# A change to a kernel

A Trainium2 kernel in raw Bass. Each change is traced through the code before it is run; then its result is given, and at the end why.

## The inputs

From the reference program:

~~~python
D_MODEL = 2048
BATCH = 1
SEQ = 256
DEPTH = 1
DEC_BATCH = 8
DEC_SEQ = 8
PAST_LEN = 2048
PAGE_SIZE = 128
LRU_WIDTH = D_MODEL // 2
LRU_BLOCKS = 16
LRU_BLOCK = LRU_WIDTH // LRU_BLOCKS
LRU_C = 8.0
CONV_WIDTH = 4
DN_HEAD_DIM = 128
DN_HEADS = (D_MODEL // 2) // DN_HEAD_DIM
DN_DK = DN_HEAD_DIM
DN_DV = DN_HEAD_DIM
DN_QK = DN_HEADS * DN_DK
DN_VW = DN_HEADS * DN_DV
DN_CHUNK = 64
POOL_WIDTH = D_MODEL // 2
POOL_WINDOWS = (2, 4, 8, 16)
POOL_GROUPS = 4
POOL_GROUP = POOL_WIDTH // POOL_GROUPS
POOL_BUF = 15
D_FF = 4 * D_MODEL
EPS = 1e-6
IN_SPLITS = (LRU_WIDTH, LRU_WIDTH, DN_QK, DN_QK, DN_VW, DN_VW, DN_HEADS, DN_HEADS, POOL_WIDTH, D_MODEL, D_MODEL, D_MODEL)
D_IN = sum(IN_SPLITS)
kernel_name = 'hybrid_rglru_deltanet_pool_step'
~~~

The reference program's inputs, by name, type and shape:

~~~text
x_prompt: float32 [1, 256, 2048]
x_sample: float32 [8, 8, 2048]
state_lru_h: float32 [1, 8, 1024]
state_lru_conv: float32 [1, 8, 3, 1024]
state_dn_s: float32 [1, 8, 8, 128, 128]
state_dn_conv: float32 [1, 8, 3, 3072]
state_pool: float32 [1, 8, 15, 1024]
norm_mix: float32 [1, 2048]
w_in: float32 [1, 2048, 13328]
lru_conv_w: float32 [1, 4, 1024]
lru_conv_b: float32 [1, 1024]
lru_gate_a_w: float32 [1, 16, 64, 64]
lru_gate_a_b: float32 [1, 1024]
lru_gate_x_w: float32 [1, 16, 64, 64]
lru_gate_x_b: float32 [1, 1024]
lru_lambda: float32 [1, 1024]
dn_conv_w: float32 [1, 4, 3072]
dn_a_log: float32 [1, 8]
dn_dt_bias: float32 [1, 8]
dn_norm_w: float32 [1, 128]
pool_w: float32 [1, 4, 256, 256]
pool_scale: float32 [1, 1024]
w_br_lru: float32 [1, 1024, 2048]
w_br_dn: float32 [1, 1024, 2048]
w_br_pool: float32 [1, 1024, 2048]
w_out: float32 [1, 2048, 2048]
norm_mlp: float32 [1, 2048]
w_up: float32 [1, 2048, 8192]
w_down: float32 [1, 8192, 2048]
norm_final: float32 [2048]
~~~

## The kernel

This version passes the check below. Parts that the changes do not touch are left out, as marked.

~~~python
from contextlib import ExitStack
import numpy as np
import concourse.bass as bass
from concourse import mybir
ALU = mybir.AluOpType
ACT = mybir.ActivationFunctionType
F32 = mybir.dt.float32
F32R = mybir.dt.float32r
P = 128
D = 2048
NP, DB, DT = 256, 8, 8
NS = DB * DT
N = NP + NS
W = D // 2
FF = 4 * D
KD, KW = D // P, W // P
# ... lines 17 to 27 left out
C_MIX, C_MLP, C_FIN, C_CW = 0, KD, 2 * KD, 3 * KD
# ... lines 29 to 45 left out
class Chain:
    def __init__(self, eng, sem):
        self.eng, self.sem, self.n, self.loop = eng, sem, 0, None
    def link(self, ins):
        ins.then_inc(self.sem, 1)
        self.n += 1
        if self.loop is None:
            self.eng.wait_ge(self.sem, self.n)
        else:
            it, start, first, per = self.loop
            self.eng.wait_ge(self.sem, it * per + (self.n - first * per))
# ... lines 57 to 63 left out
def cols(t, index, width, lo=0, n=None, rows=P):
# ... lines 65 to 68 left out
def build(nc, A):
    with ExitStack() as ctx:
# ... lines 71 to 77 left out
        LO = nc.alloc_sbuf_tensor_at("lo", [P, RING * TILE], F32R, offset=at_raw)
        XH, XL = sb("x_hi", KD * N, F32R), sb("x_lo", KD * N, F32R)
        OH, OL = sb("o_hi", KW * N, F32R), sb("o_lo", KW * N, F32R)
        MG = sb("merged", KD * N)
        at_qkv = place[0]
        QKV = sb("qkv", 24 * N)
        SCR = sb("scratch", 24 * N)
        at_end = place[0]
        MH = nc.alloc_sbuf_tensor_at("merged_hi", [P, KD * N], F32R, offset=at_qkv + 4 * KD * N)
        ML = nc.alloc_sbuf_tensor_at("merged_lo", [P, KD * N], F32R, offset=at_qkv + 8 * KD * N)
        assert at_qkv + 12 * KD * N == at_end
        X2 = QKV[:, 0:KD * N]
        V0 = 16 * N
        PRM = sb("params", NPAR)
        R = sb("rms_scale", N)
# ... lines 93 to 99 left out
        ident, ones = sb("ident", P), sb("ones", P)
# ... lines 101 to 109 left out
        def scr(lo, n, rows=P):
# ... lines 111 to 116 left out
        SQ8, SQA = MG[:, 0:8 * N], MG[:, 0:2 * N]
        GQ = (G2, G2, G2, MG[:, 14 * N:16 * N])
# ... lines 119 to 144 left out
        T0, T1, T2 = RT[0], RT[1], scr(17 * N, N)
        SQB, TOK = QKV[:, 16 * N:18 * N], scr(18 * N, 5 * 4)
        tokens = ((P, 0), (P, P), (NS, 2 * P))
        MB = [ctx.enter_context(nc.psum_tensor(f"main{i}", [P, 512], F32)) for i in range(4)]
        AX = [ctx.enter_context(nc.psum_tensor(f"aux{i}", [P, 512], F32)) for i in range(4)]
        def sem(name):
            return ctx.enter_context(nc.semaphore(name))
        raw_full = [sem(f"raw_full{i}") for i in range(RING)]
        hi_ready = sem("hi_ready")
        lo_ready, tile_used, evacuated = sem("lo_ready"), sem("tile_used"), sem("evacuated")
        (const_loaded, conv_in_loaded, ones_ready, masks_ready, xhi_ready, xlo_ready, sq_used, var_ready, sqrt_ready) = map(sem, (
            "const_loaded", "conv_in_loaded", "ones_ready", "masks_ready", "xhi_ready", "xlo_ready", "sq_used", "var_ready",
            "sqrt_ready"))
        x_loaded = [sem(f"x_loaded{i}") for i in range(8)]
        sqx_ready, sqx_pool, sqx_sum = sem("x_squares"), sem("x_squares_pool"), sem("x_squares_sum")
        prefix_ready, tail_copied, conv_ready, th_ready, qkv_ready = map(sem, (
            "prefix_ready", "tail_copied", "conv_ready", "th_ready", "qkv_ready"))
        (row_a, row_b, row_c, row_d, row_e, row_f, row_g, row_psum, row_cols, row_beg, qk_sq) = map(sem, (
            "row_abs", "row_exp", "row_one_plus", "row_ln", "row_decay", "row_decay_exp", "row_gamma", "row_psum",
            "row_cols", "row_exp_cols", "qk_sq"))
        (gw_loaded, gates_psum, gate_tanh, la_ready, a_ready, m_ready, root_ready, h_ready, lho_copied,
         gsq_ready, gin_ready, gth_ready) = map(sem, (
            "gw_loaded", "gates_psum", "gate_tanh", "log_a_ready", "a_ready", "one_minus_a2", "root_ready",
            "h_ready", "lho_copied", "gelu_sq", "gelu_in", "gelu_tanh"))
        of_ready, ohi_ready, o_ready = sem("of_ready"), sem("ohi_ready"), sem("o_ready")
        gate_ready, merged_ready, mhi_ready, mlo_ready = map(sem, (
            "gate_ready", "merged_ready", "merged_hi_ready", "merged_lo_ready"))
        (rm_ready, bc_psum, dt_ready, dt_exp, dtm_ready, qg_ready, khat_ready, vt_ready, tok_psum, tok_scaled,
         lt_ready, xt_psum, x_ready, y_psum, y_ready, z_psum, uw_psum, w0_ready, s1_psum, s1_ready, ws_ready,
         w1_psum, w_ready, fin_psum, dn_done, ss_loaded, ss_stored) = map(sem, (
            "dn_rows", "dn_bcast_psum", "dn_decay_in", "dn_decay_exp", "dn_decay_masked", "dn_qg", "dn_khat",
            "dn_v_copied", "dn_tok_psum", "dn_tok_scaled", "dn_lt", "dn_xt_psum", "dn_x", "dn_y_psum", "dn_y",
            "dn_z_psum", "dn_uw_psum", "dn_w0", "dn_s1_psum", "dn_s1", "dn_ws", "dn_w1_psum", "dn_w", "dn_fin_psum",
            "dn_done", "dn_state_loaded", "dn_state_stored"))
        pool_loaded, pfx_ready, ptail_copied, d_ready, py_psum = map(sem, (
            "pool_loaded", "pool_prefix", "pool_tail", "pool_d", "pool_psum"))
        osq_ready, o_ss_psum, ro_ready, zm_ready, zb_psum, zr_tanh = map(sem, (
            "o_sq", "o_ss_psum", "o_scale_rows", "z_rows", "z_bcast", "z_tanh"))
        x2_loaded, sq2_ready, sq2_used, sq2_sum, xh2_ready, xg2_ready = map(sem, (
            "residual_loaded", "sq2_ready", "sq2_used", "sq2_sum", "xh2_ready", "xg2_ready"))
        hf_ready, hm_ready, out_ready = map(sem, ("relu2_hi", "relu2_lo", "out_ready"))
# ... lines 186 to 191 stand in the diff
        @block.sync
        def _(sp):
            def load_x(i):
                sp.dma_start(MG[:, 2 * i * N:2 * (i + 1) * N], A["x"][:, 2 * i * N:2 * (i + 1) * N]) \
                    .then_inc(x_loaded[i], 16)
            def load(n0, per, it, j, w, row, col):
                n = n0 + it * per + j
                slot = n % RING
                if n >= RING:
                    sp.wait_ge(tile_used, n + 1)
                rows = w[row:row + 512] if isinstance(row, int) else w[bass.ds(row, 512)]
                src = rows[:, col:col + 256] if isinstance(col, int) else rows[:, bass.ds(col, 256)]
                sp.dma_start(RAW[:, slot * TILE:(slot + 1) * TILE].rearrange("p (b c) -> p b c", b=4),
                             src.rearrange("(b p) c -> p b c", p=P)).then_inc(raw_full[slot], 16)
            def first(j):
                load(0, 8, 0, j, A["w_in"], j // 2 * 512, Q0 + j % 2 * 256)
            def qkv(it):
                for j in range(8):
                    load(QKV_N, 8, it, j, A["w_in"], j % 4 * 512, it * 512 + (Q0 + j // 4 * 256))
            def lru(it):
                for j in range(8):
                    load(LRU_N, 8, it, j, A["w_in"], j % 4 * 512, it * 256 + (XL0, GL0)[j // 4])
            def gated(it, n0, name):
                for s in range(2):
                    for j in range(4):
                        load(n0, 12, it, 6 * s + j, A["w_in"], j * 512, it * 512 + (G0[name] + s * 256))
                    for j in range(2):
                        load(n0, 12, it, 6 * s + 4 + j, A["w_back"], BACK[name] + j * 512, it * 512 + s * 256)
            load_x(0)
            first(0)
            load_x(1)
            first(1)
            for i in (2, 3):
                load_x(i)
            for j in (2, 3):
                first(j)
            for i in (4, 5, 6, 7):
                load_x(i)
            for j in (4, 5, 6, 7):
                first(j)
            for j in range(2):
                slot = (BA_N + j) % RING
                sp.wait_ge(tile_used, BA_N + j + 1)
                sp.dma_start(RAW[:, slot * TILE:(slot + 1) * TILE].rearrange("p (b c) -> p b c", b=8),
                             A["w_in"][j * 1024:(j + 1) * 1024, BA0:BA0 + P]
                             .rearrange("(b p) c -> p b c", p=P)).then_inc(raw_full[slot], 16)
            for it in range(1, 6):
                qkv(it)
            for it in range(0, 4):
                lru(it)
            for it in range(0, 4):
                gated(it, GPL_N, "lru")
            for j in range(16):
                load(POOL_N, 16, 0, j, A["w_in"], j % 4 * 512, U0 + j // 4 * 256)
            for it in range(0, 4):
                gated(it, GPP_N, "pool")
            for j in range(16):
                load(Z_N, 16, 0, j, A["w_in"], j % 4 * 512, Z0 + j // 4 * 256)
            for it in range(0, 4):
                gated(it, GPD_N, "dn")
            for it in range(0, 4):
                for j in range(8):
                    load(OUT_N, 8, it, j, A["w_back"], j % 4 * 512, it * 512 + j // 4 * 256)
            for it in range(8):
                for j in range(16):
                    load(MLP_N, 32, it, j, A["w_up"], j % 4 * 512, it * 1024 + j // 4 * 256)
# ... lines 258 to 265 stand in the diff
        @block.gpsimd
        def _(pool):
            ch = Chain(pool, pool_step)
            pool.memset(ones[:], 1.0).then_inc(ones_ready, 1)
            def select(t, pattern, base, mult, op=ALU.is_ge, fill=0.0):
                ch.link(pool.affine_select(out=t, in_=t, compare_op=op, fill=fill, base=base,
                                           pattern=pattern, channel_multiplier=mult))
            pool.memset(EONE[:], 0.0)
            pool.memset(PAD[0][:, 0:CW - 1], 0.0)
            pool.memset(PAD[1][:, 0:CW - 1], 0.0)
            pool.memset(ident[:], 0.0)
            pool.memset(MASKI[:], 1.0)
            pool.memset(LM[:], 1.0)
            pool.memset(M1T[:], 1.0)
            pool.memset(BM[:], 1.0)
            pool.memset(RS[:].bitcast(F32), 0.0)
            pool.memset(SELS[:].bitcast(F32), 0.0)
            pool.memset(ID2[:], 0.0)
            pool.memset(SEG, 1.0)
            pool.memset(SMALL[:, 0:2], 1.0)
            for g in range(GROUPS):
                pool.memset(RC[:, 16 * g:16 * (g + 1)], 1.0 / (2 << g))
            ch.link(pool.memset(F16[:], 0.0))
            pool.memset(EONE[:, 15:16], 1.0)
            ch.link(pool.memset(SELS[0:8, 0:P].bitcast(F32), 1.0))
            ch.link(pool.memset(SELS[32:40, 0:P].bitcast(F32), 1.0))
            for g in range(GROUPS):
                for t in range((2 << g) - 1):
                    pool.memset(RC[:, 16 * g + t:16 * g + t + 1], 1.0 / (t + 1))
            pool.memset(SEG[:, 0:NP:P], 0.0)
            pool.memset(SEG[:, NP:N:DT], 0.0)
            pool.memset(SMALL[0:HEADS, 0:1], float(P) ** -0.5)
            select(ident[:], [[-1, P]], 0, 1, ALU.not_equal, 1.0)
            select(SMALL[:, 1:2], [[0, 1]], -HEADS, 1)
            for c in range(2):
                select(MASKI[:, c * P:(c + 1) * P], [[1, P]], 0, -1)
            select(MASKI[:, NP:N], [[1, NS]], 0, -1)
            select(MASKI[:, NP:N], [[-DT, DB], [0, DT]], 0, 1)
            select(MASKI[:, NP:N], [[DT, DB], [0, DT]], DT - 1, -1)
            select(BM[:], [[-DT, DB]], 0, 1)
            select(BM[:], [[DT, DB]], DT - 1, -1)
# ... lines 307 to 336 left out
            for r in (0, 32):
# ... lines 338 to 340 left out
                ins = pool.tensor_tensor(ID2[r:r + 16, :], ident[r:r + 16, r:r + 8], ident[r:r + 16, r + 8:r + 16],
# ... lines 342 to 432 left out
            for g in range(GROUPS):
                if g:
                    pool.wait_ge(d_ready, g)
                    pool.wait_ge(ptail_copied, g)
                for m in range(2):
                    c = 2 * g + m
                    ins = pool.tensor_copy(samples[m][:, :, 0:PB],
                                           PI[:, c * 120:(c + 1) * 120].rearrange("p (b t) -> p b t", b=DB))
                ins.then_inc(pfx_ready, 1)
                pool.wait_ge(pfx_ready, g + 1)
                pool.wait_ge(evacuated, POOL_T + 2 * g + 2 + BANKS)
                for m in range(2):
                    c = 2 * g + m
                    pool.tensor_copy(PO[:, c * 135:c * 135 + PB], ups[:, m, NP:NP + PB])
                    ins = pool.tensor_copy(
                        PO[:, c * 135 + PB:(c + 1) * 135].rearrange("p (b t) -> p b t", b=DB),
                        samples[m][:, :, DT:DT + PB])
                ins.then_inc(ptail_copied, 1)
            pool.wait_ge(ptail_copied, GROUPS)
            pool.dma_start(A["pool_out"], PO).then_inc(out_stored, 16)
            pool.wait_ge(out_stored, 48)
            pool.wait_ge(o_ready, 8)
            rows(4)
            half(4)
            pool.wait_ge(ro_ready, 1)
            for s in range(4):
                if s:
                    pool.wait_ge(zb_psum, s)
                for m in range(2):
                    h = 2 * s + m
                    ins = pool.tensor_scalar(ZRM[m], RS[:, 0:N].bitcast(F32), ID2[:, h:h + 1], None, ALU.mult)
                ins.then_inc(zm_ready, 1)
            pool.wait_ge(o_ready, 12)
            pool.dma_start(X2, A["x"]).then_inc(x2_loaded, 16)
            pool.wait_ge(mlo_ready, 8)
            for n in (*range(1, 8), *range(9, 15)):
                pool.wait_ge(sq2_ready, n)
                if n > 1:
                    pool.wait_ge(sq2_used, n - 1)
                acc = SQA if n < 8 else SQB
                if n in (1, 9):
# ... lines 474 to 479 stand in the diff
            for j in range(tiles):
                split(n0, per, it, j)
                for step in after.get(j + 1, ()):
                    step()
        def walk_ahead(split, n0, per, it, tiles, after):
            split(n0, per, it, 0)
            for j in range(tiles):
                if j + 1 < tiles:
                    split(n0, per, it, j + 1)
                for step in after.get(j + 1, ()):
                    step()
        def lru_steps(step, it):
            return {pos: [lambda k=k: step(it, k) for k in ks]
                    for pos, ks in ((3, (0,)), (4, (1,)), (5, (2, 3)), (6, (4,)), (7, (5, 6, 7)))}
        def qkv_steps(rms, silu, rows):
            steps = {0: [rms], 1: [lambda: silu(0)], 4: [lambda: silu(1)]}
            for s in range(2, 11):
                steps[4 * s - 1] = [lambda s=s: silu(s)]
            for i, part in enumerate((0, 1, 6, 2, 4, 5)):
                steps[10 + 4 * i] = [lambda part=part: rows(part)]
            return steps
        def down_tile(d):
            return 16 + d // 2 * 4 + 2 + d % 2
        def dn_place(k, peeled):
            if peeled:
                after = (0, 6, 11, 14, 17, 21, 24, 28, 30, 33, 35, 38, 40, 43, 45, 48, 51, 54, 59)[k]
                return 5 + after // 8, after % 8
            if k < 6:
                return ((1, 7), (2, 5), (3, 7), (4, 2), (4, 5), (4, 7))[k]
            return (5 + (k - 6) // 2, (3, 7)[k % 2]) if k < 18 else (11, 6)
        def dn_steps(step, h, late):
            steps = {}
            for k in range(19):
                pos = dn_place(k, False)[0] + 4
                if (pos > 12) == late:
                    steps.setdefault(pos - 12 * late, []).append(lambda k=k: step(h, k))
            return steps
        @block.scalar
        def _(act):
            ch = Chain(act, act_step)
            act.dma_start(PRM[:], A["params"]).then_inc(const_loaded, 16)
            act.dma_start(LH0[:], A["lru_h0"]).then_inc(const_loaded, 16)
            def split(n0, per, it, j):
# ... lines 523 to 526 left out
                act.activation(HI[:, slot * TILE:(slot + 1) * TILE], RAW[:, slot * TILE:(slot + 1) * TILE],
                               ACT.Copy).then_inc(hi_ready, 1)
# ... lines 529 to 534 left out
            for g in range(4):
# ... lines 536 to 538 left out
                for k in range(4 * g, 4 * g + 4):
                    if k % 2 == 0:
                        act.wait_ge(x_loaded[k // 2], 16)
                    act.activation(XH[:, k * N:(k + 1) * N], MG[:, k * N:(k + 1) * N], ACT.Copy,
                                   scale=PRM[:, C_MIX + k:C_MIX + k + 1]).then_inc(xhi_ready, 1)
                split(0, 8, 0, 2 * g + 1)
                for i in (2 * g, 2 * g + 1):
                    act.activation(QKV[:, 2 * i * N:2 * (i + 1) * N], MG[:, 2 * i * N:2 * (i + 1) * N],
# ... lines 547 to 550 left out
            def row_scalars(part):
# ... lines 552 to 562 left out
                if part == 3:
                    act.wait_ge(row_cols, 1)
                    for c, n in enumerate((P, P, NS)):
# ... lines 566 to 586 left out
            def qk_squares(i):
                if i == 0:
                    act.wait_ge(qkv_ready, 8)
                    act.wait_ge(xlo_ready, KD)
# ... lines 591 to 595 left out
            def lru_step(it, k):
# ... lines 597 to 618 left out
                elif k == 5:
                    act.wait_ge(of_ready, it + 1)
                    act.activation(cols(OH, it, 2 * N), GL, ACT.Copy).then_inc(ohi_ready, 1)
# ... lines 622 to 632 left out
            def dn_step(h, k):
                if k == 0:
# ... lines 635 to 638 left out
                    act.activation(VT, cols(QKV, h, N, V0), ACT.Copy).then_inc(vt_ready, 1)
                elif k == 1:
                    act.wait_ge(tok_psum, h + 1)
                    for c, n in enumerate((P, P, NS)):
                        act.activation(VB[0:n, c * P:(c + 1) * P], AX[2][0:n, c * P:(c + 1) * P], ACT.Copy,
                                       scale=cols(COL, h, 1, c * 56 + 16, 1, n))
                    for c, n in enumerate((P, P, NS)):
                        act.activation(KBG[0:n, c * P:(c + 1) * P], AX[3][0:n, c * P:(c + 1) * P], ACT.Copy,
                                       scale=cols(COL, h, 1, c * 56 + 48, 1, n))
                    for c, n in enumerate((P, P, NS)):
                        ins = act.activation(KDC[0:n, c * P:(c + 1) * P], AX[3][0:n, c * P:(c + 1) * P], ACT.Copy,
                                             scale=cols(COL, h, 1, c * 56 + 40, 1, n))
                    ins.then_inc(tok_scaled, 1)
                elif k == 15:
                    act.wait_ge(uw_psum, h + 1)
                    act.activation(W0, AX[0][:, 0:P], ACT.Copy)
                    act.activation(U12[:, 0:P], AX[0][:, P:2 * P], ACT.Copy)
                    act.activation(U12[0:NS, P:2 * P], AX[0][0:NS, 2 * P:3 * P], ACT.Copy)
                    act.activation(COMB[:, P:N], AX[1][:, P:N], ACT.Copy, scale=-1.0).then_inc(w0_ready, 1)
                elif k == 16:
                    act.wait_ge(s1_psum, h + 1)
                    act.activation(S1, AX[2][:, 0:P], ACT.Copy).then_inc(s1_ready, 1)
# ... lines 661 to 673 left out
            def pool_hi(g):
                act.wait_ge(of_ready, 4 + g + 1)
                act.activation(OH[:, 2 * g * N:2 * (g + 1) * N], DD, ACT.Copy).then_inc(ohi_ready, 1)
# ... lines 677 to 683 left out
            def z_gate(s):
# ... lines 685 to 687 left out
                act.activation(OH[:, 2 * s * N:2 * (s + 1) * N], O1, ACT.Copy).then_inc(ohi_ready, 1)
            walk(split, Z_N, 16, 0, 16, {**late(3, GPP_T, 4), 4: [o_squares], 6: [lambda: root(3)],
                                         8: [lambda: z_gate(0)], 12: [lambda: z_gate(1)], 16: [lambda: z_gate(2)]})
            def merged_hi(strip):
                act.wait_ge(merged_ready, strip + 1)
                act.activation(cols(MH, strip, 2 * N), cols(MG, strip, 2 * N), ACT.Copy, scale=0.5) \
# ... lines 694 to 702 left out
            def residual(s):
                act.wait_ge(evacuated, s * 2 + (OUT_T + 2 + BANKS))
                if not isinstance(s, int) or s:
                    act.wait_ge(sq2_used, s)
                act.activation(GS[:], cols(X2, s, 2 * N), ACT.Square).then_inc(sq2_ready, 1)
                for m in range(2):
                    ins = act.activation(cols(XH, s, 2 * N, m * N, N), cols(X2, s, 2 * N, m * N, N), ACT.Copy,
                                         scale=cols(PRM, s, 2, C_MLP + m, 1))
                ins.then_inc(xh2_ready, 1)
            def out(it, after):
                walk(split, OUT_N, 8, it, 8, {**after, 8: [lambda: residual(it * 2)]})
            out(0, late_dn(3))
            for it in range(1, 4):
                out(it, {4: [lambda: residual(it * 2 - 1)]})
            def relu2(it, s):
                act.wait_ge(evacuated, it * 24 + (MLP_T + 2 * s + 2 + BANKS))
                if not isinstance(it, int) or it * 4 + s:
                    act.wait_ge(hm_ready, it * 4 + s)
                ch.link(act.activation(HF, GS[:], ACT.Square))
                act.activation(OH[:, 2 * s * N:2 * (s + 1) * N], HF, ACT.Copy).then_inc(hf_ready, 1)
            def mlp(it, after):
                ups_ = {8 + 4 * s: [lambda s=s: relu2(it, s)] for s in range(4)}
                walk(split, MLP_N, 32, it, 32, {**ups_, **after})
            def last_squares(d):
                act.wait_ge(evacuated, 7 * 24 + MLP_T + 8 + 2 * d + 2 + BANKS)
                act.wait_ge(sq2_used, 8 + d)
                act.activation(GS[:], X2[:, 2 * d * N:2 * (d + 1) * N], ACT.Square).then_inc(sq2_ready, 1)
                if d < 6:
                    for c in (2 * d, 2 * d + 1):
                        ins = act.activation(MG[:, c * N:(c + 1) * N], X2[:, c * N:(c + 1) * N], ACT.Copy,
                                             scale=PRM[:, C_FIN + c:C_FIN + c + 1])
                    ins.then_inc(gained, 1)
            mlp(0, {4: [lambda: residual(7)], 6: [lambda: root(4)]})
            for it in range(1, 7):
                mlp(it, {})
            mlp(7, {down_tile(d) + 4: [lambda d=d: last_squares(d)] for d in range(6)})
            last_squares(6)
            act.activation(TOK[:, 16:17], ones[:, 0:1], ACT.Sqrt)
            for m in range(2):
                act.wait_ge(evacuated, 7 * 24 + MLP_T + 8 + 2 * 7 + m + 1 + BANKS)
                if m == 0:
                    act.wait_ge(last_summed, 1)
                act.activation(GS[:, m * N:(m + 1) * N], X2[:, (14 + m) * N:(15 + m) * N], ACT.Square) \
# ... lines 746 to 751 stand in the diff
            link = ch.link
            dve.sem_inc(lo_ready, RING)
            dve.sem_inc(evacuated, BANKS)
            def tt(out, a, b, op):
                return dve.tensor_tensor(out, a, b, op)
            def ts(out, a, s1, op0, s2=None, op1=None):
                return dve.tensor_scalar(out, a, s1, s2, op0, op1) if op1 is not None else \
                    dve.tensor_scalar(out, a, s1, None, op0)
            def stt(out, a, s, b, op0, op1):
                return dve.scalar_tensor_tensor(out=out, in0=a, scalar=s, in1=b, op0=op0, op1=op1)
            def split(n0, per, it, j):
                slot = (n0 + it * per + j) % RING
                dve.wait_ge(hi_ready, it * per + (n0 + j + 1))
                t = slice(slot * TILE, (slot + 1) * TILE)
                tt(LO[:, t], RAW[:, t], HI[:, t].bitcast(F32), ALU.subtract).then_inc(lo_ready, 1)
            def tile_done(n0, per, it, j):
                dve.wait_ge(tile_used, it * per + (n0 + j + 1 + RING))
            def rsqrt(n, ss, t0, t1, t2, out, inv_n, rows_scale=None):
                link(ts(t0, ss, inv_n, ALU.mult, EPS, ALU.add))
                dve.sem_inc(var_ready, 1)
                dve.wait_ge(sqrt_ready, n)
                link(dve.reciprocal(t1, t1))
                link(tt(t2, t1, t1, ALU.mult))
                link(tt(t2, t2, t0, ALU.mult))
                link(ts(t2, t2, -0.5, ALU.mult, 1.5, ALU.add))
                ins = tt(out, t1, t2, ALU.mult)
                if rows_scale is not None:
                    link(ins)
                    ins = ts(out, out, rows_scale, ALU.mult)
                return ins
            dve.wait_ge(const_loaded, 32)
            for lo, hi in ((C_CW, C_CW + 24 * CW), (C_GA, C_GX + KW), (C_DNW, C_DNW + 1)):
                ins = ts(PRM[:, lo:hi], PRM[:, lo:hi], 0.5, ALU.mult)
            link(ins)
            for g in range(4):
                split(0, 8, 0, 2 * g)
                for k in range(4 * g, 4 * g + 4):
                    dve.wait_ge(xhi_ready, k + 1)
                    c = slice(k * N, (k + 1) * N)
                    stt(XL[:, c], MG[:, c], PRM[:, C_MIX + k:C_MIX + k + 1], XH[:, c].bitcast(F32),
# ... lines 792 to 798 left out
            def rms_first():
                dve.wait_ge(sq_used, 1)
                link(rsqrt(1, AX[0][:, 0:N], T0, T1, T2, R[:], 1.0 / D))
            def beta_a():
                dve.wait_ge(masks_ready, 1)
                tile_done(BA_N, 2, 0, 1)
                link(tt(ROW[0], AX[3][0:16, 0:N], R[0:16, :], ALU.mult))
            def scaled(t, dst_prompt, dst_samples):
                b = MB[t % 4]
                tt(dst_prompt, b[:, 0:NP], R[:, 0:NP], ALU.mult)
                tt(dst_samples, b[:, NP:N].rearrange("p (b t) -> p b t", b=DB),
                   R[:, NP:N].rearrange("p (b t) -> p b t", b=DB), ALU.mult).then_inc(evacuated, 1)
# ... lines 811 to 846 left out
            def row_scalars(part):
# ... lines 848 to 867 left out
                elif part == 2:
# ... lines 869 to 876 left out
                    link(tt(sp_[:, NP:N].rearrange("p (b t) -> p b t", b=DB), g3,
                            g3[:, :, DT - 1:DT].to_broadcast([16, DB, DT]), ALU.subtract))
# ... lines 879 to 895 left out
                elif part == 3:
# ... lines 897 to 902 left out
                    for c, n in enumerate((P, P, NS)):
# ... lines 904 to 921 left out
            def lru_step(it, k):
# ... lines 923 to 949 left out
                elif k == 3:
                    tile_done(LRU_N, 8, it, 7)
                    for m in range(2):
                        tt(GL[:, m * N:(m + 1) * N], MB[2 + m][:, 0:N], R[:], ALU.mult).then_inc(evacuated, 1)
# ... lines 954 to 971 left out
            def gate(n0, t0, it, s):
                tile_done(n0, 12, it, 6 * s + 3)
                dve.wait_ge(evacuated, it * 8 + (t0 + 4 * s + BANKS))
                for m in range(2):
                    tt(GS[:, m * N:(m + 1) * N], MB[m][:, 0:N], R[:], ALU.mult).then_inc(evacuated, 1)
            def merge(n0, t0, g0, it, s, branch):
                tile_done(n0, 12, it, 6 * s + 5)
                dve.wait_ge(gate_ready, it * 2 + (g0 + s + 1))
                for m in range(2):
                    dst = GS[:, m * N:(m + 1) * N] if branch else cols(MG, it, 4 * N, (2 * s + m) * N, N)
# ... lines 982 to 986 left out
                sums = cols(MG, it, 4 * N, 2 * s * N, 2 * N)
# ... lines 988 to 997 left out
            def dn_step(h, k):
                if k == 0:
                    dve.wait_ge(bc_psum, h + 1)
                    for c, (n, lo, hi) in enumerate(((P, 0, P), (P, P, 2 * P), (NS, NP, N))):
# ... lines 1002 to 1007 left out
                elif k == 1:
# ... lines 1009 to 1013 left out
                    m = M1T[:, None, :].to_broadcast([P, 2, P])
# ... lines 1015 to 1017 left out
                    idb = ident[:, None, :].to_broadcast([P, 2, P])
                    tt(XT[:, 0:NP].rearrange("p (c i) -> p c i", c=2), idb,
                       YY[:, 0:NP].rearrange("p (c i) -> p c i", c=2), ALU.subtract)
                    tt(XT[0:NS, NP:N], ident[0:NS, 0:NS], YY[0:NS, NP:N], ALU.subtract).then_inc(lt_ready, 1)
# ... lines 1022 to 1027 left out
                elif k < 15 and k % 2:
# ... lines 1029 to 1031 left out
                    ins = tt(YY[:, 0:NP].rearrange("p (c i) -> p c i", c=2),
                             AX[1][:, 0:NP].rearrange("p (c i) -> p c i", c=2),
                             m[:, None, :].to_broadcast([P, 2, P]), ALU.mult)
# ... lines 1035 to 1050 left out
                elif k == 17:
# ... lines 1052 to 1054 left out
                    tt(WX.rearrange("p (b v) -> p b v", b=4), U12[0:NS, None, P:2 * P].to_broadcast([NS, 4, P]),
                       BM[0:NS, 0:4, None].to_broadcast([NS, 4, P]), ALU.mult).then_inc(w_ready, 1)
# ... lines 1057 to 1089 left out
            def pool_sums(g):
# ... lines 1091 to 1107 left out
                link(tt(F16[:].rearrange("p (m c) -> p m c", m=2), src[:, :, PB:PB + 16],
                        RC[:, None, 16 * g:16 * (g + 1)].to_broadcast([P, 2, 16]), ALU.mult))
# ... lines 1110 to 1139 left out
            def z_out(s):
                tile_done(Z_N, 16, 0, 4 * s + 3)
                for m in range(2):
                    tt(GS[:, m * N:(m + 1) * N], MB[2 * (s % 2) + m][:, 0:N], R[:], ALU.mult).then_inc(evacuated, 1)
# ... lines 1144 to 1186 left out
            def rms_mlp():
                dve.wait_ge(sq2_used, 8)
                link(rsqrt(4, AX[0][:, 0:N], T0, T1, T2, R[:], 1.0 / D))
            def relu2(it, s):
                tile_done(MLP_N, 32, it, 4 * s + 3)
                for m in range(2):
                    stt(GS[:, m * N:(m + 1) * N], MB[2 * (s % 2) + m][:, 0:N], 0.0, R[:], ALU.max, ALU.mult) \
                        .then_inc(evacuated, 1)
                dve.wait_ge(hf_ready, it * 4 + (s + 1))
                c = slice(2 * s * N, 2 * (s + 1) * N)
                tt(OL[:, c], HF, OH[:, c].bitcast(F32), ALU.subtract).then_inc(hm_ready, 1)
            def down(it, d):
                tile_done(MLP_N, 32, it, down_tile(d))
                for m in range(2):
                    x = X2[:, (2 * d + m) * N:(2 * d + m + 1) * N]
                    tt(x, MB[2 * (d % 2) + m][:, 0:N], x, ALU.add).then_inc(evacuated, 1)
            def mlp(it, after):
                own = {8 + 4 * s: [lambda s=s: relu2(it, s)] for s in range(4)}
                own.update({down_tile(d) + 4: [lambda d=d: down(it, d)] for d in range(6)})
                walk(split, MLP_N, 32, it, 32, {**own, **after})
            mlp(0, {4: [lambda: residual(3, 1), fold_squares], 6: [rms_mlp]})
            for it in range(1, 8):
                mlp(it, {2: [lambda it=it: down(it - 1, 6)], 3: [lambda it=it: down(it - 1, 7)]})
            down(7, 6)
            dve.wait_ge(last_half, 1)
            tt(X2[:, 14 * N:15 * N], MB[2][:, 0:N], X2[:, 14 * N:15 * N], ALU.add).then_inc(evacuated, 1)
            dve.wait_ge(sq2_used, 14)
            dve.wait_ge(sq2_ready, 15)
            link(tt(SQB, SQB, GS[:], ALU.add))
            tt(SQB[:, 0:N], SQB[:, 0:N], SQB[:, N:2 * N], ALU.add).then_inc(last_summed, 1)
            link(dve.memset(TOK[:, 0:16], 1.0))
            tile_done(MLP_N, 32, 7, 31)
            tt(X2[:, 15 * N:16 * N], MB[3][:, 0:N], X2[:, 15 * N:16 * N], ALU.add).then_inc(evacuated, 1)
            dve.wait_ge(last_sums, 1)
            for c, (n, lo) in enumerate(tokens):
                ins = ts(TOK[0:n, c:c + 1], AX[c][0:n, 0:1], 1.0 / D, ALU.mult, EPS, ALU.add)
            link(ins)
            dve.sem_inc(tok_var, 1)
            v, y, t, r = (TOK[:, 4 * i:4 * i + 3] for i in range(4))
            dve.wait_ge(tok_root, 1)
            link(dve.reciprocal(y, y))
            link(tt(t, y, y, ALU.mult))
            link(tt(t, t, v, ALU.mult))
            link(ts(t, t, -0.5, ALU.mult, 1.5, ALU.add))
# ... lines 1231 to 1237 stand in the diff
                else:
                    ins = stt(MG[:, c], X2[:, c], PRM[:, C_FIN + k:C_FIN + k + 1], AX[3][:, 0:N], ALU.mult, ALU.mult)
                ins.then_inc(out_ready, 1)
        @block.tensor
        def _(pe):
            pe.sem_inc(tile_used, RING)
            def product(bank, hi, lo, xh, xl, first, last):
                pe.matmul(bank, hi, xh, start=first, stop=False)
                pe.matmul(bank, hi, xl, start=False, stop=False)
                return pe.matmul(bank, lo, xh, start=False, stop=last)
            def tile(n0, per, t0, tper, it, j, t, kb, blocks, xh, xl, wait=None, between=(), half=None):
                slot = (n0 + it * per + j) % RING
                pe.wait_ge(lo_ready, it * per + (n0 + j + 1 + RING))
                if wait is not None:
                    pe.wait_ge(*wait)
                for m in range(2):
                    if kb == 0:
                        pe.wait_ge(evacuated, it * tper + (t0 + t + m + 1))
                    for k in range(4):
                        at = slot * TILE + k * 256 + m * P
                        x = slice((kb + k) * N, (kb + k + 1) * N)
                        ins = product(MB[(t + m) % 4][:, 0:N], HI[:, at:at + P], LO[:, at:at + P],
                                      xh[:, x], xl[:, x], kb + k == 0, kb + k == blocks - 1)
                        for b, step in between:
                            if b == 4 * m + k and b < 7:
                                step()
                    if half is not None and m == 0:
                        ins.then_inc(half, 1)
                ins.then_inc(tile_used, 1)
                for b, step in between:
                    if b == 7:
                        step()
            def first_tile(j):
                g, s = j // 2, j % 2
                pe.wait_ge(lo_ready, j + 1 + RING)
                for k in range(4 * g, 4 * g + 4):
                    pe.wait_ge(xlo_ready, k + 1)
                    x = slice(k * N, (k + 1) * N)
                    for m in range(2):
                        at = j % RING * TILE + k % 4 * 256 + m * P
                        ins = product(MB[2 * s + m][:, 0:N], HI[:, at:at + P], LO[:, at:at + P], XH[:, x], XL[:, x],
                                      k == 0, k == KD - 1)
# ... lines 1280 to 1284 left out
            def beta_a(j):
                slot = (BA_N + j) % RING
                pe.wait_ge(lo_ready, BA_N + j + 1 + RING)
                for k in range(8 * j, 8 * j + 8):
                    x = slice(k * N, (k + 1) * N)
                    at = slot * TILE + k % 8 * P
                    ins = product(AX[3][:, 0:N], HI[:, at:at + P], LO[:, at:at + P], XH[:, x], XL[:, x],
                                  k == 0, k == KD - 1)
# ... lines 1293 to 1306 left out
            def turn_rows():
                pe.wait_ge(row_g, 1)
                for c, (n, lo, hi) in enumerate(((P, 0, P), (P, P, 2 * P), (NS, NP, N))):
                    for i, row in enumerate((ROW[9], ROW[2], ROW[8])):
                        ins = pe.transpose(AX[0][0:n, c * 48 + i * 16:c * 48 + (i + 1) * 16], row[:, lo:hi],
                                           ident[0:16, 0:16])
# ... lines 1313 to 1344 left out
            def dn_step(h, k, first):
# ... lines 1346 to 1358 left out
                elif k == 1:
# ... lines 1360 to 1364 left out
                    for c, (n, lo, hi) in enumerate(units):
                        pe.transpose(AX[2][0:n, c * P:(c + 1) * P], VT[:, lo:hi], ident[:])
                        ins = pe.transpose(AX[3][0:n, c * P:(c + 1) * P], KT[:, lo:hi], ident[:])
                    ins.then_inc(tok_psum, 1)
                elif k == 2:
                    pe.wait_ge(lt_ready, h + 1)
                    for n, lo, hi in units[0:2]:
                        pe.transpose(AX[0][:, lo:hi], XT[:, lo:hi], ident[:])
                    mm(AX[0][0:NS, NP:N], XT[:, NP:N], ident[:, 0:NS]).then_inc(xt_psum, 1)
# ... lines 1374 to 1389 left out
                elif k == 15:
                    pe.wait_ge(x_ready, h * 7 + 7)
                    for c, (n, lo, hi) in enumerate(units):
# ... lines 1393 to 1407 left out
                elif k == 17:
# ... lines 1409 to 1411 left out
                    pe.transpose(AX[1][0:NS, 2 * P:3 * P], WS[:, 0:NS], ident[:]).then_inc(w1_psum, 1)
# ... lines 1413 to 1469 left out
                for m in range(2):
                    ins = pe.matmul(AX[m][:, 0:N], SELS[:, 0:P], ZRM[m], start=True, stop=True)
                ins.then_inc(zb_psum, 1)
            for s in range(4):
                strip(Z_N, 16, Z_T, 8, 0, 4 * s, 2 * s, XH, XL,
                      between={1: [(7, o_sums)], 5: [(7, lambda: z_rows(0))], 9: [(7, lambda: z_rows(1))],
                               13: [(7, lambda: z_rows(2))]})
            gated(0, GPD_N, GPD_T, None, 12, 8, {1: [(7, lambda: z_rows(3))]})
            for it in range(1, 4):
                gated(it, GPD_N, GPD_T, None, None, 8)
            def sum_squares():
                pe.wait_ge(sq2_sum, 1)
                pe.matmul(AX[0][:, 0:N], ones[:], SQA[:, 0:N], start=True, stop=True).then_inc(sq2_used, 1)
            def out(it):
                for s in range(2):
                    strip(OUT_N, 8, OUT_T, 4, it, 4 * s, 2 * s, MH, ML,
                          waits=(lambda i: (mlo_ready, 2 * (i + 1))) if isinstance(it, int) and s == 0 else None)
            out(0)
            for it in range(1, 4):
                out(it)
            def mlp(it, between):
                for s in range(4):
                    strip(MLP_N, 32, MLP_T, 24, it, 4 * s, 2 * s, XH, XL, between=between,
                          waits=(lambda i: (xg2_ready, 2 * (i + 1))) if isinstance(it, int) and it + s == 0 else None)
                for j in range(16):
                    d, half = j // 4 * 2 + j % 2, j // 2 % 2
                    tile(MLP_N, 32, MLP_T, 24, it, 16 + j, 8 + 2 * d, 4 * half, 8, OH, OL,
                         (hm_ready, it * 4 + 2 * (half + 1)) if j in (0, 2) else None,
                         half=last_half if it == 7 and j == 15 else None)
            mlp(0, {3: [(7, sum_squares)]})
            for it in range(1, 8):
                mlp(it, {})
            def token_sums(block, first, last):
                for c, (n, lo) in enumerate(tokens):
                    ins = pe.matmul(AX[c][0:n, 0:1], block[:, lo:lo + n], ones[:, 0:1], start=first, stop=last)
                return ins
            pe.wait_ge(last_summed, 1)
            token_sums(SQB[:, 0:N], True, False)
            for m in range(2):
                pe.wait_ge(last_squared, m + 1)
# ... lines 1510 to 1519 stand in the diff
           lru_lambda, dn_conv_w, dn_a_log, dn_dt_bias, dn_norm_w, pool_w, pool_scale,
           w_br_lru, w_br_dn, w_br_pool, w_out, norm_mlp, w_up, w_down, norm_final):
    import concourse.bacc as bacc
    from concourse.bass_utils import run_bass_kernel_spmd
    a = lambda t: np.asarray(t)
    chan = lambda t: np.ascontiguousarray(t.reshape(t.shape[0], -1, P).transpose(2, 1, 0)).reshape(P, -1)
    vec = lambda t: a(t).reshape(-1, P).T
    head_rows = lambda t: np.pad(a(t).reshape(-1, 1), ((HEADS, P - 2 * HEADS), (0, 0)))
    x = np.concatenate([a(x_prompt).reshape(NP, D), a(x_sample).reshape(NS, D)])
    conv_w = np.concatenate([a(dn_conv_w)[0], a(lru_conv_w)[0]], axis=1)
    conv_in = np.concatenate([a(state_dn_conv)[0], a(state_lru_conv)[0]], axis=2).reshape(DB * (CW - 1), -1)
    params = np.concatenate([vec(norm_mix), vec(norm_mlp), vec(norm_final), chan(conv_w), vec(lru_conv_b),
                             vec(lru_gate_a_b), vec(lru_gate_x_b), vec(lru_lambda), vec(pool_scale),
                             vec(dn_norm_w), head_rows(dn_a_log), head_rows(dn_dt_bias)], axis=1)
    gates = np.zeros((P, KW, 2, P), np.float32)
    for g, t in enumerate((lru_gate_a_w, lru_gate_x_w)):
        t = a(t)[0].reshape(KW, 2, 64, 64)
        for i in range(2):
            gates[64 * i:64 * (i + 1), :, g, 64 * i:64 * (i + 1)] = t[:, i].transpose(1, 0, 2)
    inputs = {
        "x": chan(x), "params": params, "gates": gates.reshape(P, -1), "conv_in": chan(conv_in),
        "lru_h0": chan(a(state_lru_h)[0]), "pool_in": chan(a(state_pool)[0].reshape(DB * PB, W)),
        "pool_w": a(pool_w)[0].reshape(GROUPS, 2, P, GW_).transpose(2, 0, 1, 3).reshape(P, -1),
        "s_in": a(state_dn_s)[0], "w_in": a(w_in)[0],
        "w_back": np.concatenate([a(w_out)[0], a(w_br_lru)[0], a(w_br_dn)[0], a(w_br_pool)[0]]),
        "w_up": a(w_up)[0], "w_down": a(w_down)[0],
    }
    inputs = {k: np.ascontiguousarray(t) for k, t in inputs.items()}
    outputs = {"y": (P, KD * N), "conv_out": (P, CT * 27), "lru_out": (P, KW * (DB + 1)),
               "pool_out": (P, KW * (DB + 1) * PB), "s_out": (DB, HEADS, P, P), "p_out": (HEADS, P, P)}
    nc = bacc.Bacc("TRN2", target_bir_lowering=False, num_devices=1)
    A = {k: nc.dram_tensor("in_" + k, t.shape, F32, kind="ExternalInput").ap() for k, t in inputs.items()}
    A.update({k: nc.dram_tensor("out_" + k, s, F32, kind="ExternalOutput").ap() for k, s in outputs.items()})
    build(nc, A)
    r = run_bass_kernel_spmd(nc, [{"in_" + k: t for k, t in inputs.items()}], core_ids=[0]).results[0]
    rows = lambda k, n: r["out_" + k].reshape(P, -1, n).transpose(2, 1, 0).reshape(n, -1)
    y, conv, lru, pooled = rows("y", N), rows("conv_out", 27), rows("lru_out", 9), rows("pool_out", 135)
    return (y[:NP].reshape(1, NP, D), y[NP:].reshape(DB, DT, D),
            lru[0:1].reshape(1, 1, W), conv[0:3, 3 * W:].reshape(1, 1, 3, W),
            r["out_p_out"].reshape(1, 1, HEADS, P, P), conv[0:3, :3 * W].reshape(1, 1, 3, 3 * W),
# ... lines 1560 to 1563 left out
~~~

## The check

Each version is built for the chip and then run in the instruction-level simulator with its race detector on. The run must end, and the outputs must be finite and agree with the reference within bounds. A version can fail by a data race, a semaphore race, a deadlock, NaN or inf, wrong values, a read of memory that it has not written, or a refusal by the build. The simulator fills memory that was never written with NaN and refuses most reads of bytes that still belong to an earlier tile. The race detector takes semaphore waits and drains, with what follows from them, as order. Queue order serves between TensorE's matmuls and transposes, except in the row-tile case below; on another engine it does not order a compute instruction's write after an earlier compute instruction's read, whatever the distance. It also counts as data races, when nothing orders them, two engines on one PSUM bank and 32-partition quadrant, reads included; two matmuls from different row tiles of one tiling mode into one bank and quadrant; and two Pool instructions in which different Q7 cores both read or both write the same 16 partitions, the cores being counted from each operand's start partition. A wait on an engine's compute instruction covers its earlier compute instructions. Most reads of SBUF or PSUM bytes last written under another tensor's name are refused, padding included.

## Change 1, to the kernel above

~~~diff
--- before.py
+++ after.py
@@ -186,6 +186,7 @@
         (last_half, last_squared, last_summed, last_sums, tok_var, tok_root, tok_rms, rms_spread, gained) = map(sem, (
             "last_half", "last_squared", "last_summed", "last_sums", "token_var", "token_root", "token_rms",
             "rms_spread", "gained"))
+        rms_copied, pool_scaled = sem("rms_copied"), sem("pool_scaled")
         out_stored, y_stored = sem("out_stored"), sem("y_stored")
         dve_step, act_step, pool_step = sem("dve_step"), sem("act_step"), sem("pool_step")
         block = ctx.enter_context(nc.Block())
@@ -258,8 +259,11 @@
                 for j in range(16):
                     d = j // 4 * 2 + j % 2
                     load(MLP_N, 32, it, 16 + j, A["w_down"], it * 1024 + j // 2 % 2 * 512, d * 256)
-            for i in range(8):
-                sp.wait_ge(out_ready, 2 * (i + 1))
+            for i in (0, 1, 2, 4, 3, 6, 7, 5):
+                if i in (4, 5):
+                    sp.wait_ge(pool_scaled, i - 3)
+                else:
+                    sp.wait_ge(out_ready, 2 * (i + 1) if i < 4 else 2 * (i - 1))
                 sp.dma_start(A["y"][:, 2 * i * N:2 * (i + 1) * N], MG[:, 2 * i * N:2 * (i + 1) * N]) \
                     .then_inc(y_stored, 16)
             sp.wait_ge(y_stored, 128)
@@ -474,6 +478,12 @@
                     pool.tensor_copy(acc, GS[:]).then_inc(sq2_used, 1)
                 else:
                     pool.tensor_tensor(acc, acc, GS[:], ALU.add).then_inc(sq2_used, 1)
+            pool.wait_ge(gained, 6)
+            pool.wait_ge(rms_copied, 1)
+            for k in (8, 10):
+                pair = MG[:, k * N:(k + 2) * N].rearrange("p (m c) -> p m c", m=2)
+                pool.tensor_tensor(pair, pair, R[:, None, :].to_broadcast([P, 2, N]), ALU.mult) \
+                    .then_inc(pool_scaled, 1)
         def joined(a, b):
             return {i: [*a.get(i, ()), *b.get(i, ())] for i in {*a, *b}}
         def walk(split, n0, per, it, tiles, after):
@@ -746,6 +756,8 @@
                     .then_inc(last_squared, 1)
             act.wait_ge(tok_var, 1)
             act.activation(TOK[:, 4:7], TOK[:, 0:3], ACT.Sqrt).then_inc(tok_root, 1)
+            act.wait_ge(rms_spread, 2)
+            act.activation(R[:], AX[2][:, 0:N], ACT.Copy).then_inc(rms_copied, 1)
         @block.vector
         def _(dve):
             ch = Chain(dve, dve_step)
@@ -1231,7 +1243,7 @@
             tt(r, y, t, ALU.mult).then_inc(tok_rms, 1)
             dve.wait_ge(rms_spread, 1)
             dve.wait_ge(gained, 6)
-            for k in range(KD):
+            for k in (*range(8), *range(12, KD)):
                 c = slice(k * N, (k + 1) * N)
                 if k < 12:
                     ins = tt(MG[:, c], MG[:, c], AX[3][:, 0:N], ALU.mult)
@@ -1510,10 +1522,11 @@
                 ins = token_sums(GS[:, m * N:(m + 1) * N], False, m == 1)
             ins.then_inc(last_sums, 1)
             pe.wait_ge(tok_rms, 1)
-            for c, (n, lo) in enumerate(tokens):
-                ins = pe.matmul(AX[3][:, lo:lo + n], TOK[:, 12 + c:13 + c].to_broadcast([P, P]), ident[:, 0:n],
-                                start=True, stop=True)
-            ins.then_inc(rms_spread, 1)
+            for bank in (AX[3], AX[2]):
+                for c, (n, lo) in enumerate(tokens):
+                    ins = pe.matmul(bank[:, lo:lo + n], TOK[:, 12 + c:13 + c].to_broadcast([P, P]), ident[:, 0:n],
+                                    start=True, stop=True)
+                ins.then_inc(rms_spread, 1)
 LINKS = {"lru": 8, "gpl": 4, "gpp": 6, "rglru": 1}
 def kernel(x_prompt, x_sample, state_lru_h, state_lru_conv, state_dn_s, state_dn_conv, state_pool,
            norm_mix, w_in, lru_conv_w, lru_conv_b, lru_gate_a_w, lru_gate_a_b, lru_gate_x_w, lru_gate_x_b,
~~~

### Trace

1. The hunks, in order.
 - Semaphores `rms_copied` and `pool_scaled` are added.
 - SP's output loop goes through pairs 0, 1, 2, 4, 3, 6, 7, 5. Pairs 4 and 5 wait on `pool_scaled`, the rest on renumbered `out_ready` counts.
 - Pool, after its sum-of-squares loop, waits on `gained` and `rms_copied`, then multiplies MG blocks 8–9 and 10–11 in place by a broadcast `R`.
 - ACT ends with a copy of `AX[2][:, 0:N]` into `R`.
 - DVE's last loop drops k = 8..11.
 - PE spreads the token scales into AX[3], then AX[2], with one `rms_spread` increment each.

2. Semaphore budget. The printed declarations come to about 122 names with the two new ones, plus RING of `raw_full`. RING's value is in lines left out, but a ring of SBUF tiles adds only a few; the Trainium skill's overview states 256 semaphores per core, of which some are reserved. No SBUF is added.

3. SP counts. DVE now runs k = 0..7 and 12..15, each `ins.then_inc(out_ready, 1)`, 12 in all.
 - Pair 0 waits for 2, pair 1 for 4, pair 2 for 6, and pair 3 for 8 (k = 7).
 - Pair 6 waits for 2*(6-1) = 10, which is k = 12 and 13.
 - Pair 7 waits for 12, k = 14 and 15.
 - Pair 4 waits for `pool_scaled` 1 and pair 5 for 2.
 - Eight DMAs of 16 give 128, matching `sp.wait_ge(y_stored, 128)`.

 No count exceeds what its producer gives, and every block is covered by its producer's wait.

4. Can a different increment meet one of these waits? `out_ready` comes from DVE alone and `pool_scaled` from two consecutive Pool instructions. Each Q7 core takes the second only after its share of the first, and an instruction completes when all eight cores are done, so count 1 belongs to k = 8. `rms_spread` comes from PE alone, whose matmuls complete in program order by the Trainium skill's TensorE page. DVE's wait for 1 means AX[3] is full and ACT's wait for 2 means AX[2] is full.

5. PE's new writes to AX[2]. The bank was last written by `token_sums`, `AX[2][0:64, 0:1]`, and read by DVE in `ts(TOK[0:n, c:c + 1], AX[c][0:n, 0:1], ...)`. Could PE overwrite it under that read? DVE links those reads before `dve.sem_inc(tok_var, 1)`, and `tok_rms` comes later on DVE. PE's `pe.wait_ge(tok_rms, 1)` precedes both banks, so the read is finished. The three matmuls cover columns 0..127, 128..255 and 256..319 on all 128 partitions, so `AX[2][:, 0:N]` is fully written. Each has `start=True`, which clears bits and not data; no later matmul accumulates there.

6. Bank conflict? After `rms_spread` 1, DVE reads AX[3] while PE writes AX[2]; then ACT reads AX[2] while DVE still reads AX[3]. Each `aux` tensor is [P, 512] fp32, one whole 2 KiB bank, so these are different banks. ACT touches AX[2] only after PE's last write to it. Pool touches no PSUM: its operands are MG and `R`.

7. Overwriting `R`. Its last DVE readers are the `relu2` steps, such as `stt(GS[...], MB[...], 0.0, R[:], ALU.max, ALU.mult)` for it = 7, s = 3. ACT writes `R` after `rms_spread` 2, which follows PE's wait on `tok_rms`; that DVE instruction is later than every `relu2`, so the wait covers them.
 - DVE's final loop uses AX[3] in both branches, never `R`.
 - Earlier ACT reads, if the omitted lines have any, come before ACT's `tok_root` increment, which DVE waits on before `tok_rms`.
 - Earlier Pool reads precede `sq2_used` 14, which DVE also waits for.

 All earlier users of `R` are therefore ordered before the copy.

8. Pool's reads of MG. `last_squares(d)` for d = 0..5 writes blocks 2d and 2d+1 and increments `gained` on the second block, six in total. Blocks 8, 9 come from d = 4 and 10, 11 from d = 5. `pool.wait_ge(gained, 6)` covers both, including the un-incremented first block of each pair. The name is the same tensor, `merged`, so no foreign bytes are read. `R` is written under `rms_scale` by ACT and read after `rms_copied` 1.

9. Does anything else touch MG 8..11 at that time? DVE skips exactly k = 8..11, and its other writes are to 0..7 and 12..15. Pool's accumulator `SQA` is MG blocks 0–1, outside the range. The two Pool instructions write disjoint pairs and start at partition 0, so core k serves the same 16 partitions in each; neither reads the other's output. In place, input and output have the same pattern. SP's DMA for pair 4 reads only blocks 8–9 after `pool_scaled` 1, while Pool may be writing 10–11.

10. Operands. `pair` is [128, 2, 320] over 640 contiguous elements; `R[:, None, :].to_broadcast([P, 2, N])` has step 0 in the middle dimension and the same shape. Partition comes from dim 0, and all operands are fp32 in SBUF. `ACT.Copy` from PSUM into SBUF fp32 is legal.

11. Values. The matmul puts `TOK[j, 12 + c]` in every partition of column `lo + j`, in AX[2] as in AX[3]. ACT copies it, so Pool forms MG times the same token scale that DVE formed. `MG[8..11]` already carries `C_FIN`, applied by ACT. DVE's k < 12 branch still serves 0..7 and the `else` branch serves 12..15.

12. Cycles. Pool's loop ends with `sq2_used` 14, needing only `sq2_ready` 14 from ACT. It reaches the new waits after that increment, so DVE's `sq2_used` 14 is not held. ACT's wait on `rms_spread` 2 stands after `tok_root`, the last thing DVE needs from it. PE's second bank waits on nothing new. SP waiting for Pool before pair 3 delays only stores. The chain DVE, PE, ACT, Pool, SP has no edge back.

13. Weighing: no fault was found. The riskiest new access is ACT's overwrite of `R`, still the RMS scale in `relu2`; `act.wait_ge(rms_spread, 2)`, behind PE's wait on `tok_rms`, closes it. Next is PE's reuse of AX[2], closed by that same `tok_rms` wait. The forecast is that this version should pass.

Verdict before the run: it passes the check (chance of passing: 92 in 100).

### Result

The version passed the check. It also gave the right result on a Trainium2 chip.

## Why change 1 passed

A near version failed with a data race:

~~~text
PsumBankConflict: PSUM bank conflict (core 0): DVE READ(aux3) and the earlier Activation READ(aux3) both use PSUM bank 7, partitions 0-31, and nothing orders them: the earlier instruction is Activation instruction #953 and engine DVE is only synchronized with Activation instructions through #952.
Prior Instruction I-4043 : ACT Activation wait:S[rms_spread]>=1 out=[dt.float32@rms_scale_62_set:[[320, 128], [1, 320]]] in=[dt.float32@aux3_set:[[512, 128], [1, 320]], 0, 1, 0] func=ActivationFunctionType.Copy  update:S[rms_copied]++1
[cut]
~~~

From that version to this one:

~~~diff
--- before.py
+++ after.py
@@ -757,6 +757,6 @@
             act.wait_ge(tok_var, 1)
             act.activation(TOK[:, 4:7], TOK[:, 0:3], ACT.Sqrt).then_inc(tok_root, 1)
-            act.wait_ge(rms_spread, 1)
-            act.activation(R[:], AX[3][:, 0:N], ACT.Copy).then_inc(rms_copied, 1)
+            act.wait_ge(rms_spread, 2)
+            act.activation(R[:], AX[2][:, 0:N], ACT.Copy).then_inc(rms_copied, 1)
         @block.vector
         def _(dve):
@@ -1523,8 +1523,9 @@
             ins.then_inc(last_sums, 1)
             pe.wait_ge(tok_rms, 1)
-            for c, (n, lo) in enumerate(tokens):
-                ins = pe.matmul(AX[3][:, lo:lo + n], TOK[:, 12 + c:13 + c].to_broadcast([P, P]), ident[:, 0:n],
-                                start=True, stop=True)
-            ins.then_inc(rms_spread, 1)
+            for bank in (AX[3], AX[2]):
+                for c, (n, lo) in enumerate(tokens):
+                    ins = pe.matmul(bank[:, lo:lo + n], TOK[:, 12 + c:13 + c].to_broadcast([P, P]), ident[:, 0:n],
+                                    start=True, stop=True)
+                ins.then_inc(rms_spread, 1)
 LINKS = {"lru": 8, "gpl": 4, "gpp": 6, "rglru": 1}
 def kernel(x_prompt, x_sample, state_lru_h, state_lru_conv, state_dn_s, state_dn_conv, state_pool,
~~~

The change gives the broadcast token scale a second reader. DVE's last loop still reads `AX[3][:, 0:N]` from PSUM, while ACT must copy the same values into `R` for Pool, which cannot read PSUM. The easiest place to break is that copy: both engines become ready once the scale is spread, and nothing orders ACT's read against DVE's reads.

In the near version ACT waited for `rms_spread` 1 and read `AX[3][:, 0:N]`. The message names exactly that pair: `DVE READ(aux3)` and `Activation READ(aux3)` on PSUM bank 7, partitions 0-31, with nothing ordering them. Two reads suffice. The PSUM page states the rule: two engines must not be on one bank and 32-partition quadrant at once, reads against reads included.

Here `for bank in (AX[3], AX[2]):` spreads the scale twice, and `act.activation(R[:], AX[2][:, 0:N], ACT.Copy)` reads a different bank, behind `act.wait_ge(rms_spread, 2)`. DVE keeps AX[3]. PE's write to AX[2] is behind `pe.wait_ge(tok_rms, 1)`, which follows DVE's linked reads of `AX[c][0:n, 0:1]`, so the second bank meets no earlier reader.

The trace in hindsight. The forecast was right. Step 6 decided it: DVE on AX[3] and ACT on AX[2] use different banks, and ACT waits for PE's last write. Step 5 closes PE's reuse of AX[2] through `tok_rms`. Recounted: 12 `out_ready` increments, with waits 2, 4, 6, 8, 10, 12; `pool_scaled` 1 and 2; eight stores of 16 make 128. Step 2 could not see RING's value, and step 7 covered possible ACT reads of `R` in left-out lines by order alone. The pass settles the doubts on the semaphore budget and the Pool operands. The weighing ranked the overwrite of `R` first, though the near version broke at the bank that step 6 treats.

To carry over. When a change gives a PSUM result a second reader on another engine, check whether a wait orders the two reads or each reader has its own bank; two unordered reads of one bank and quadrant already conflict.
